# A change to a kernel

A Trainium2 kernel in raw Bass. Each change is traced through the code before it is run; then its result is given, and at the end why.

## The inputs

From the reference program:

~~~python
D_MODEL = 1024
BATCH = 1
SEQ = 1024
DEPTH = 1
DEC_BATCH = 8
DEC_SEQ = 8
PAST_LEN = 2048
PAGE_SIZE = 128
H_ATT = 8
DH_ATT = 64
H_IDX = 8
D_IDX = 64
TOPK_MAX = 256
Q_BLOCK = 128
LRU_W = 512
LRU_BLOCKS = 8
LRU_BS = LRU_W // LRU_BLOCKS
CONV_W = 4
LRU_C = 8.0
H_MEM = 4
DH_MEM = 128
N_MEM = 256
D_FF = 2816
N_BRANCH = 3
EPS = 1e-6
IN_SIZES = (H_ATT * DH_ATT, H_ATT * DH_ATT, H_ATT * DH_ATT, H_IDX * D_IDX, D_IDX, H_IDX,
            LRU_W, LRU_W, H_MEM * DH_MEM, N_BRANCH * D_MODEL)
D_IN = sum(IN_SIZES)
kernel_name = "hybrid_dsa_rglru_memxattn_macaron_step"
~~~

The reference program's inputs, by name, type and shape:

~~~text
x_prompt: float32 [1, 1024, 1024]
x_sample: float32 [8, 8, 1024]
cache_k: float32 [1, 160, 128, 8, 64]
cache_v: float32 [1, 160, 128, 8, 64]
cache_kidx: float32 [1, 160, 128, 64]
page_table: int32 [8, 16]
cache_mem_k: float32 [1, 8, 256, 4, 128]
cache_mem_v: float32 [1, 8, 256, 4, 128]
state_conv: float32 [1, 8, 3, 512]
state_h: float32 [1, 8, 512]
mem_prompt: float32 [1, 256, 1024]
norm_ffn1_g: float32 [1, 1024]
w_ffn1_in: float32 [1, 1024, 5632]
w_ffn1_out: float32 [1, 2816, 1024]
norm_mix_g: float32 [1, 1024]
w_in: float32 [1, 1024, 6728]
q_norm_g: float32 [1, 64]
k_norm_g: float32 [1, 64]
w_attn_o: float32 [1, 512, 1024]
conv_w: float32 [1, 4, 512]
conv_b: float32 [1, 512]
lru_wa: float32 [1, 8, 64, 64]
lru_ba: float32 [1, 512]
lru_wi: float32 [1, 8, 64, 64]
lru_bi: float32 [1, 512]
lru_lambda: float32 [1, 512]
w_lru_o: float32 [1, 512, 1024]
norm_mem_g: float32 [1, 1024]
w_mem_kv: float32 [1, 1024, 1024]
mem_q_norm_g: float32 [1, 128]
mem_k_norm_g: float32 [1, 128]
w_mem_o: float32 [1, 512, 1024]
w_out: float32 [1, 1024, 1024]
norm_ffn2_g: float32 [1, 1024]
w_ffn2_in: float32 [1, 1024, 5632]
w_ffn2_out: float32 [1, 2816, 1024]
~~~

## The kernel

This version passes the check below. Parts that the changes do not touch are left out, as marked.

~~~python
from contextlib import ExitStack, contextmanager
import numpy as np
import concourse.bass as bass
from concourse import mybir
F32 = mybir.dt.float32
F32R = mybir.dt.float32r
BF16 = mybir.dt.bfloat16
I32 = mybir.dt.int32
ALU = mybir.AluOpType
ACT = mybir.ActivationFunctionType
AX = mybir.AxisListType
P = 128
SEQ = 1024
DEC_B = 8
DEC_T = 8
NS = DEC_B * DEC_T
NT = SEQ + NS
D = 1024
KT = D // P
D_FF = 2816
H = 8
DH = 64
HD = H * DH
# ... lines 24 to 29 left out
N_MEM = 256
# ... lines 31 to 34 left out
TAKEN = -3e38
# ... lines 36 to 57 left out
    def sem(name):
        given.append(nc.alloc_semaphore(name=name))
        return given[-1]
# ... lines 61 to 65 left out
AT_C = AT_W + 9 * 4096
# ... lines 67 to 69 left out
AT_B = AT_END - 14592
def transposes_pe(pe, nc, jobs, ident, bank, ready, evicted, done):
    for n, job in enumerate(jobs):
        for sem, value in job["needs"]:
# ... lines 74 to 82 left out
def transposes_evict(eng, copy, jobs, which, bank, done, evicted):
    for n, job in enumerate(jobs):
        if n % 2 != which:
            continue
# ... lines 87 to 97 left out
class Operands:
# ... lines 99 to 104 left out
    def __init__(self, sem, mem, bank, bank_t, x, gain, ones, ident, tag, first_bank, small, hi_order=HI_ORDER, lo_order=LO_ORDER):
        self.bank, self.bank_t, self.x, self.gain, self.ones, self.ident = bank, bank_t, x, gain, ones, ident
# ... lines 107 to 114 left out
        self.root = mem.at(f"op_root{tag}", [P, 9], F32, small)
# ... lines 116 to 122 left out
    def act_table(self, act):
        act.wait_ge(self.eps_set, 1)
        act.activation(self.root[:, 8:9], self.eps[:, 0:1], ACT.Sqrt)
    def act_root(self, act, s, squares):
# ... lines 127 to 129 left out
        out = act.activation(self.root[:, first:full], squares[:, first:full], ACT.Sqrt, bias=self.eps[:, 0:1],
                             scale=1.0 / D)
        if last > full:
            out = act.activation(self.root[0:NS, full:last], squares[0:NS, full:last], ACT.Sqrt,
                                 bias=self.eps[0:NS, 0:1], scale=1.0 / D)
        out.then_inc(self.rooted, 1)
    def dve_invert(self, dve, s):
# ... lines 137 to 139 left out
        out = dve.reciprocal(self.root[:, first:full], self.root[:, first:full])
        if last > full:
            out = dve.reciprocal(self.root[0:NS, full:last], self.root[0:NS, full:last])
        out.then_inc(self.inverted, 1)
    def dve_diag(self, dve, s, tiles=None):
# ... lines 145 to 148 left out
        for t in tiles or range(first, last):
            w = TT[t][1]
            dve.tensor_scalar(self.diag[0:w, t - first, 0:w], self.ident[0:w, 0:w], self.root[0:w, t:t + 1], None,
# ... lines 152 to 235 left out
class Feed:
# ... lines 237 to 239 left out
    def __init__(self, sem, mem, bank, bank_t, ops, x, raw, w_hi, w_lo, w_in, w_out, tag, start=FIRST, turned=0):
        self.bank, self.bank_t, self.ops, self.x = bank, bank_t, ops, x
        self.start, self.turned = start, turned
# ... lines 243 to 313 left out
    def high_part(self, act, p):
# ... lines 315 to 330 left out
        act.copy(self.ring_hi[(p + self.turned) % self.RING], self.source(p)).then_inc(self.high, 1)
    def low_part(self, pool, p):
        pool.wait_ge(self.high, p + 1)
        pool.tensor_tensor(self.ring_lo[(p + self.turned) % self.RING], self.source(p), self.ring_hi[(p + self.turned) % self.RING].bitcast(F32),
                           ALU.subtract).then_inc(self.low, 1)
    def out_low_part(self, dve, i, n):
        p = PIECES * i + 2 * OPS + n
        dve.wait_ge(self.high, p + 1)
        dve.tensor_tensor(self.ring_lo[(p + self.turned) % self.RING], self.source(p), self.ring_hi[(p + self.turned) % self.RING].bitcast(F32),
                          ALU.subtract).then_inc(self.low_out, 1)
    def last_low_part(self, dve, i, t):
        p = PIECES * i + OPS * t + A22
        if i < self.ROUNDS:
            dve.wait_ge(self.high, p + 1)
            dve.tensor_tensor(self.ring_lo[(p + self.turned) % self.RING], self.source(p),
                              self.ring_hi[(p + self.turned) % self.RING].bitcast(F32),
# ... lines 347 to 376 left out
    def product(self, pe, g, n):
# ... lines 378 to 396 left out
        hi, lo = self.ring_hi[(p + self.turned) % self.RING], self.ring_lo[(p + self.turned) % self.RING]
# ... lines 398 to 400 left out
    def down(self, pe, i, hooks, after=None):
# ... lines 402 to 405 left out
        def part(j, c, r, start, stop):
            p = PIECES * i + 14 + 2 * (j // 4) + r
            hi, lo = self.ring_hi[(p + self.turned) % self.RING], self.ring_lo[(p + self.turned) % self.RING]
# ... lines 409 to 468 left out
    def on_act(self, act, hooks, first_highs):
        for i in range(self.ROUNDS):
# ... lines 471 to 500 left out
            if turn:
# ... lines 502 to 507 left out
                continue
# ... lines 509 to 537 left out
    def add(self, dve, i, j):
# ... lines 539 to 546 left out
        dve.scalar_tensor_tensor(to, self.bank_t[:, b:b + 2, 0:w], 0.5, to, ALU.mult, ALU.add).then_inc(self.x_added, 1)
# ... lines 548 to 666 left out
def decoder_step(nc, I, O):
    ctx = ExitStack()
    with ctx:
        mem = Memory(nc)
        bank_t = ctx.enter_context(nc.psum_tensor("bank", [P, 8, 512], F32))
        bank = [bank_t[:, b, :] for b in range(8)]
# ... lines 673 to 681 left out
        ident16 = mem.at("ident16", [P, P], BF16, AT_C + 1536)
# ... lines 683 to 689 left out
        bias = mem.at("bias", [P, 36 * P], BF16, AT_B)
# ... lines 691 to 697 left out
        with phase(nc) as sem:
            ops1 = Operands(sem, mem, bank, bank_t, x, column("g_ffn1", 0, KT), ones, ident, "_ffn1", 7, AT_C + 3808)
            feed1 = Feed(sem, mem, bank, bank_t, ops1, x, raw, w_hi, w_lo, I["w_ffn1_in"][0], I["w_ffn1_out"][0],
                         "_ffn1")
            (set_sp, set_between, set_pool, set_boxes, set_pe_hooks, set_act, set_act_hooks, set_dve,
             set_dve_hooks, set_first_highs) = setup_and_feed(nc, sem, mem, bank, feed1, x, ident, ones, ones_half, ident16, par, misc, I)
# ... lines 704 to 707 left out
            mix_sp, mix_pool, mix_pe, mix_act, mix_dve, mix_next, last_values = mixing_inputs(
                nc, sem, mem, bank, feed1, norm_mix, x, x_kept, h_hi, h_lo, raw, w_hi, w_lo, ident, I, O, scratch,
                bias, bias_s, rep, misc, column, m_hi, m_lo)
# ... lines 711 to 752 left out
        rq = mem.at("rq", [P, 8, 12], F32, AT_B - 512)
        with phase(nc) as sem:
            kh_sp, kh_pool, kh_pe, kh_act, kh_dve, kh_after = keys_and_heads(
                nc, sem, mem, bank, ident, ones, column, raw, w_hi, w_lo, qT, kT, qmT, mkT, mv, rq, I, O, scratch,
                mix_next, m_hi, m_lo, last_values)
            ops2 = Operands(sem, mem, bank, bank_t, x, column("g_ffn2", 0, KT), ones, ident, "_ffn2", 6, AT_C + 3904,
                            PLAIN_ORDER, PLAIN_ORDER)
            feed2 = Feed(sem, mem, bank, bank_t, ops2, x, raw, w_hi, w_lo, I["w_ffn2_in"][0], I["w_ffn2_out"][0],
# ... lines 761 to 763 left out
            att_sp, att_pool, att_pe, att_act, att_dve, att_prefetch, att_stack = attention(
                nc, sem, mem, bank, bank_t, ident, ident16, qT, kT, qmT, mkT, mv, rq, bias, bias_s, rep, I, O, mg_tail,
# ... lines 766 to 813 left out
def setup_and_feed(nc, sem, mem, bank, feed, x, ident, ones, ones_half, ident16, par, misc, I):
# ... lines 815 to 831 left out
    turned = sem("turned")
# ... lines 833 to 842 left out
    jobs = []
    for t, (t0, w) in enumerate(TT):
        for half in range(2):
            jobs.append(dict(
# ... lines 847 to 850 left out
    jobs[0]["needs"].append((made, 3))
    jobs.insert(8, dict(src=[prow[:, :]], dst=par[:, :], psum=lambda b: b[:, 0:N_ROWS],
# ... lines 853 to 856 left out
    def turn(pe, n):
        job = jobs[n]
# ... lines 859 to 867 left out
        mm.then_inc(turned, 1)
    def evict(eng, copy, n):
        job = jobs[n]
        eng.wait_ge(turned, n + 1)
        copy(job["dst"], job["psum"](slot(n))).then_inc(evicted if n < 9 else late_evicted, 1)
    def square(act, t):
# ... lines 874 to 878 left out
        act.activation(junk, xin[t][0:w, :].rearrange("p (k n) -> p k n", k=KT), ACT.Square,
                       accum_out=ssq[0:w, t:t + 1]).then_inc(squared, 1)
# ... lines 881 to 893 left out
    def on_pool(pool):
        pool.memset(ident[:, :], 0.0).then_inc(cleared, 1)
        pool.memset(ident16[:, :], 0.0).then_inc(cleared, 1)
        pool.memset(ones[:, :], 1.0).then_inc(made, 1)
        pool.wait_ge(cleared, 2)
        for m in (ident, ident16):
# ... lines 900 to 983 left out
    def constants(dve):
# ... lines 985 to 990 left out
        for e in range(2):
            dve.tensor_copy(misc["spread"][DH:DH + H, e * NS:(e + 1) * NS].rearrange("p (h t) -> p h t", h=H),
                            ident[DH:DH + H, DH:DH + H].unsqueeze(2).to_broadcast([H, H, DEC_T]))
# ... lines 994 to 1001 left out
def results(nc, sem, mem, bank, feed, x, ident, O):
    early = mem.at("rows_early", [P, D], F32, AT_A + 13312)
    rows = mem.at("rows", [P, 5, D], F32, AT_H)
    turned, evicted = sem("y_turned"), [sem("y_evicted_act"), sem("y_evicted_dve")]
# ... lines 1006 to 1014 left out
    def turn(pe, b, t, half):
# ... lines 1016 to 1018 left out
        mm.then_inc(turned, 1)
# ... lines 1020 to 1026 left out
    def late_evicted(eng, m):
        if by[m]:
            eng.wait_ge(evicted[1], sum(by[:m + 1]))
        else:
            eng.wait_ge(evicted[0], N0 + m + 1 - sum(by[:m + 1]))
    def late_turn(pe, m):
        for before in range(m - 1, -1, -1):
# ... lines 1034 to 1047 left out
    def act_hooks(act, i, t, n):
        if t == 0 and n == 2 and FROM <= i < FROM + N0:
# ... lines 1050 to 1052 left out
            act.wait_ge(turned, i - FROM + 1)
            act.copy(early[:, half * 512:(half + 1) * 512], bank[2][:, :]).then_inc(evicted[0], 1)
    def late_evict(eng, copy, m, me):
        t, half = LATE[m]
        w = TT[t][1]
        if by[m] == me:
            eng.wait_ge(turned, N0 + m + 1)
# ... lines 1060 to 1081 left out
class NormBehind:
# ... lines 1083 to 1146 left out
    def act_root(self, act, c):
# ... lines 1148 to 1150 left out
        act.activation(self.rs[:, t0:t0 + w], self.bank[c][:, 0:w], ACT.Sqrt, bias=self.eps[:, 0:1],
                       scale=1.0 / D).then_inc(self.rooted, 1)
# ... lines 1153 to 1203 left out
class Indexer:
    def __init__(self):
        self.order = [2, 3, 4, 5, 6, 7, "S"]
        window = {2: (15, 19), 3: (20, 27), 4: (29, 38), 5: (41, 53), 6: (55, 69), 7: (71, 87)}
        self.jobs = []
        self.slots = {}
        self.of_block = {}
        for i in self.order[:-1]:
            keys = (i + 1) * P
            mine = [(i, h, k0, min(512, keys - k0)) for h in range(H) for k0 in range(0, keys, 512)]
            a, b = window[i]
            self.of_block[i] = range(len(self.jobs), len(self.jobs) + len(mine))
            for n, job in enumerate(mine):
                self.slots.setdefault(a + n * (b - a) // len(mine), []).append(len(self.jobs))
                self.jobs.append(job)
# ... lines 1219 to 1224 left out
def bias_at(i):
    return i * (i + 1) // 2 * P
def mixing_inputs(nc, sem, mem, bank, feed, norm, x, x_kept, h_hi, h_lo, raw, w_hi, w_lo, ident, I, O, scratch, bias, bias_s, rep, misc, column, m_hi, m_lo):
# ... lines 1228 to 1255 left out
    qi_s = place("qi_s", [P, DEC_B, 2, H, DEC_T], F32, 2 * DEC_B * NS * 4)
    qi = place("qi", [P, 4, NT], F32, 4 * NT * 4)
    S = place("S", [P, 2, SEQ], F32, 2 * SEQ * 4)
# ... lines 1259 to 1261 left out
    kk_lo = place("kk_lo", [P, SEQ], F32R, SEQ * 4)
    qq = place("qq", [P, H, P], F32R, H * P * 4)
    kw_rows = place("kw_rows", [P, 9, DH + H], F32, 9 * (DH + H) * 4)
# ... lines 1265 to 1315 left out
    qq_by = qq[:, :, :].rearrange("p (j e) c -> p e j c", e=2)
# ... lines 1317 to 1499 left out
    def on_pe(pe):
# ... lines 1501 to 1510 left out
        def sample_dots(job):
            b = job % DEC_B
            pe.wait_ge(kx_copied, job + 1)
            if job == 0:
                pe.wait_ge(qi_placed, 2 * H)
# ... lines 1516 to 1541 left out
        def prompt_dots(m):
            i, h, k0, w = ix.jobs[m]
# ... lines 1544 to 1550 left out
            pe.matmul(out, qq[:, h, :], kk_hi[:, k0:k0 + w], start=True, stop=False)
            pe.matmul(out, qq[:, h, :], kk_lo[:, k0:k0 + w], start=False, stop=True).then_inc(dots, 1)
        def turn_v(n):
            j = units[n][1]
            pe.wait_ge(evicted, 3 * (n + 1))
            if j == 0:
                pe.wait_ge(relued, len(ix.jobs))
# ... lines 1558 to 1601 left out
        for q, (n, c) in enumerate(order):
# ... lines 1603 to 1620 left out
            if n == EARLY and c == 0:
# ... lines 1622 to 1627 left out
                pe.matmul(bank[7][:, 0:NS], misc["spread"][DH:DH + H, :],
                          kw[DH:DH + H, SEQ:NT], start=True, stop=True).then_inc(kw_turned, 1)
# ... lines 1630 to 1657 left out
    def on_act(act):
# ... lines 1659 to 1678 left out
        def evict(q):
# ... lines 1680 to 1703 left out
            elif kind == "v":
                if j == 0 and c == 0:
                    act.wait_ge(summed, len(ix.jobs))
# ... lines 1707 to 1716 left out
        def lru_sigmoids(j):
# ... lines 1718 to 1720 left out
            for m in range(6):
# ... lines 1722 to 1724 left out
                act.activation((gr, ig)[g][:, t0:t0 + w], bank[6 + m % 2][:, 0:w], ACT.Sigmoid,
                               bias=column(("ba", "bi")[g], j)).then_inc(gated, 1)
            act.wait_ge(lam, 2)
            act.wait_ge(gated, 6 * j + 6)
            act.activation(pw[:, :], gr[:, :], ACT.Exp, scale=sp4[:, 7, j:j + 1]).then_inc(powers, 1)
            act.activation(th[:, :], gr[:, :], ACT.Tanh, scale=sp4[:, 6, j:j + 1]).then_inc(powers, 1)
# ... lines 1731 to 1733 left out
        def memory_square(t):
# ... lines 1735 to 1738 left out
            act.activation(xp[:, 0:D], m_in(t), ACT.Square, accum_out=m_sum[:, t:t + 1]).then_inc(m_squared, 1)
        def memory_root():
            act.wait_ge(m_squared, 2)
            act.activation(m_sum[:, 2:4], m_sum[:, 0:2], ACT.Sqrt, bias=norm.eps[:, 0:1], scale=1.0 / D
                           ).then_inc(m_rooted, 1)
        def memory_scale():
            act.wait_ge(m_inverted, 1)
            for t in range(2):
                act.activation(m_in(t), m_in(t), ACT.Copy, scale=m_sum[:, 4 + t:5 + t]).then_inc(m_scaled, 1)
        def memory_high(g):
            act.wait_ge(m_turned, g + 1)
            for k in range(2):
                act.activation(m_hi[:, 2 * g + k, :], bank[6 + g % 2][:, k * N_MEM:(k + 1) * N_MEM], ACT.Copy,
                               scale=column("g_mem", 2 * g + k)).then_inc(m_high, 1)
# ... lines 1753 to 1772 left out
        for q, (n, c) in enumerate(order):
# ... lines 1774 to 1781 left out
            if n == EARLY and c == 0:
                for t, (a, rows) in enumerate(TT):
                    act.wait_ge(kw_turned, t + 1)
                    act.copy(kw_rows[0:rows, t, :], bank[3 + t % 4][0:rows, 0:DH + H]).then_inc(kw_copied, 1)
# ... lines 1786 to 1814 left out
            for m in ix.slots.get(q, []):
                w2 = ix.jobs[m][3]
# ... lines 1817 to 1820 left out
                i = ix.jobs[m][0]
                if m == ix.of_block[i][-1] and i < 7:
                    stack_high(i + 1)
            if (n, c) == (6, 0):
                act.wait_ge(lam, 1)
                act.activation(sp4[:, 1, :], sp4[:, 0, :], ACT.Exp, scale=-1.0).then_inc(lam1, 1)
# ... lines 1827 to 1853 left out
    def on_dve(dve):
# ... lines 1855 to 1861 left out
        scale = H ** -0.5 * DH ** -0.5
# ... lines 1863 to 1865 left out
        dve.tensor_scalar(kw_rows[:, 0:8, DH:DH + H], kw_rows[:, 0:8, DH:DH + H], scale, None,
# ... lines 1867 to 1869 left out
        for b in range(DEC_B):
            for e in range(2):
                rows = slice(e * NS, (e + 1) * NS)
                dve.scalar_tensor_tensor(wsel[rows, b, e, 8 * b:8 * b + 8], bank[7][rows, 8 * b:8 * b + 8], scale,
                                         misc["t8"][rows, :], ALU.mult, ALU.mult).then_inc(wsel_made, 1)
        for i in range(2):
            if i:
                dve.memset(bias[:, bias_at(i):bias_at(i) + i * P], 0.0)
            dve.tensor_copy(bias[:, bias_at(i) + i * P:bias_at(i + 1)], cb16[:, :])
        dve.wait_ge(kk_high, 1)
        dve.tensor_copy(kk_hi[DH:P, :], kk_hi[0:DH, :]).then_inc(kk_low, 1)
        for e in range(2):
            dve.tensor_tensor(kk_lo[e * DH:(e + 1) * DH, :], kw[0:DH, 0:SEQ], kk_hi[0:DH, :].bitcast(F32),
# ... lines 1883 to 1892 left out
        for h in range(H):
# ... lines 1894 to 1958 left out
        def scan(j):
            dve.wait_ge(driven, 2 * j + 2)
            a0 = pw[:, SEQ:NT].rearrange("p (b t) -> p b t", b=DEC_B)[:, :, 0]
            b0 = ig[:, SEQ:NT].rearrange("p (b t) -> p b t", b=DEC_B)[:, :, 0]
            then(dve.tensor_tensor(h0a[:, :], a0, par_columns(column("h0", 0, 32), j), ALU.mult))
            then(dve.tensor_tensor(b0, b0, h0a[:, :], ALU.add))
# ... lines 1965 to 1990 left out
        def add_head(i, m):
            _, h, k0, w = ix.jobs[m]
            dst = S[:, (i + 1) % 2, k0:k0 + w]
# ... lines 1994 to 1997 left out
            else:
                dve.wait_ge(summed, m - (ix.of_block[i][-1] + 1 - ix.of_block[i][0]) // H + 1)
# ... lines 2000 to 2017 left out
        for at_p, p in enumerate(ix.order):
# ... lines 2019 to 2022 left out
            for r_ in range(rounds):
# ... lines 2024 to 2027 left out
                after(dve.match_replace(scores, top8[0:rows, :], scores, TAKEN))
# ... lines 2029 to 2033 left out
            dst = bias_s[:, :] if p == "S" else bias[:, bias_at(p):bias_at(p + 1)]
            after(dve.tensor_scalar(dst, scores, BARRED * 1.25, BIG, ALU.is_gt, ALU.mult))
        dve.memset(rep[:, DEC_B * NS:DEC_B * NS + 16], 0.0)
        for b in range(DEC_B):
            dve.tensor_scalar(rep[:, b * NS:(b + 1) * NS].rearrange("p (h t) -> p h t", h=H),
                              t8[0:NS, :].unsqueeze(1).to_broadcast([NS, H, DEC_T]), b8[:, 8 * b:8 * b + 1], None,
                              ALU.mult)
    return on_sp, on_pool, on_pe, on_act, on_dve, (N + 2) % 3, last_values
def keys_and_heads(nc, sem, mem, bank, ident, ones, column, raw, w_hi, w_lo, qT, kT, qmT, mkT, mv, rq, I, O, scratch, first_slot, m_hi, m_lo, last_values):
# ... lines 2043 to 2136 left out
    def on_pe(pe):
        def w(which, u):
            return lambda k: which[:, place_of(u), k * P:(k + 1) * P]
        def keys(u):
# ... lines 2141 to 2186 left out
        keys(0)
        keys(1)
# ... lines 2189 to 2191 left out
        for u in range(2, 4):
            keys(u)
# ... lines 2194 to 2230 left out
    def on_act(act, first_stack):
# ... lines 2232 to 2275 left out
        for c, (t0, w_) in enumerate(CH):
            act.activation(ks[:, t0:t0 + w_], bank[c][0:KR, 0:w_], ACT.Sqrt, bias=eps[0:KR, 0:1]
# ... lines 2278 to 2296 left out
        for g in range(2):
            act.activation(mk_rs[:, 2 * g:2 * g + 2, :].rearrange("p h n -> p (h n)"), bank[g][:, :],
                           ACT.Sqrt, bias=eps[:, 0:1], scale=1.0 / P).then_inc(mk_rooted, 1)
# ... lines 2300 to 2305 left out
        act.activation(qr[:, :], qs[:, SEQ:NT], ACT.Sqrt, bias=eps[0:QR, 0:1]).then_inc(q_rooted, 1)
        copy_values(0)
        act.wait_ge(q_turned, 1)
        act.activation(qt[:, 0:8, :], bank[3][:, 0:8 * QR].rearrange("p (t h) -> p t h", h=QR), ACT.Sqrt,
                       bias=eps[:, 0:1]).then_inc(qt_rooted, 1)
# ... lines 2311 to 2316 left out
    def on_dve(dve):
# ... lines 2318 to 2358 left out
        dve.reciprocal(rq[:, :, :], qt[:, 0:8, :]).then_inc(rq_made, 1)
# ... lines 2360 to 2366 left out
    after = dict(keys_normed=(k_normed, 12), first_query=(q_gained, 1),
                 queries_gained=(q_gained, 8), sample_queries=(q_normed, 8), heads_summed=(summed, N),
                 products_done=(ready, 8), mem_values=(copied, 8), mem_rows_copied=(mk_copied, 2),
                 roots_made=(rq_made, 1), even_rows_stored=(stored[0], 64), odd_rows_stored=(stored[1], 64),
# ... lines 2371 to 2374 left out
def attention_plan():
    jobs = []
    for h in range(H):
        jobs += [("att", i, h) for i in (0, 7, 1, 6, 2, 5, 3, 4)] + [("mem", h % 2 * 4 + i, h // 2) for i in range(4)]
# ... lines 2379 to 2401 left out
    n = len(jobs)
    add("queries", 0)
    add("keys", 0)
    for s in range(n + 3):
        if s < n:
            add("scores", s)
        if 0 <= s - 3:
            kind, i, h = jobs[s - 3]
            if kind == "att" and i == 4 and h % 2 == 1:
# ... lines 2411 to 2418 left out
        if 0 <= s - 1 < n:
            kind, i, h = jobs[s - 1]
            blocks = i + 1 if kind == "att" else 2
            for g in range(0, blocks, 4):
                add("turn", s - 1, g, min(4, blocks - g))
        if s < n:
            add("exp", s)
            following = s // 12 + 1
            if s % 12 == 8 and following < H:
                add("keys", following)
            for e in slots[s % 12]:
                add(e[0], s // 12, *e[1:])
            if s % 12 == 7 and following < H:
                add("queries", following)
    return jobs, plan
def attention(nc, sem, mem, bank, bank_t, ident, ident16, qT, kT, qmT, mkT, mv, rq, bias, bias_s, rep, I, O, tail, heads):
    jobs, plan = attention_plan()
    at = AT_X + 8192
    def place(name, shape, dt, size):
        nonlocal at
        t = mem.at(name, shape, dt, at)
        at += (size + 31) // 32 * 32
        assert at <= AT_B - 512, (name, at - AT_B)
        return t
    GP, KG = 4, 3
    UP, GROUPS = PAGES + 2, PAGES // GP
    kt_two = mem.at("kt_two", [P, 2, GP, 4, P], F32, AT_H + 12 * NT * 4)
    v_ring = mem.at("v_ring", [P, UP, 512], F32, AT_W)
    vp = place("vp", [P, 2, 8, P], F32, 8192)
    qq = place("q_stack", [P, SEQ], F32R, 4096)
    kk_hi = place("k_high", [P, SEQ], F32R, 4096)
    kk_lo = place("k_low", [P, SEQ], F32R, 4096)
    kt_third = place("kt_third", [P, GP, 4, P], F32, 12288)
    kt_of = [kt_two[:, 0, :, :, :], kt_two[:, 1, :, :, :], kt_third[:, :, :, :]]
    pb = place("pb", [P, 2, SEQ], F32, 8192)
    pt = place("pt", [P, 8, P], F32, 4096)
    ps = place("ps", [P, PAST + DEC_T], F32, (PAST + DEC_T) * 4)
    pts = place("pts", [P, (PAGES + 1) * NS + 16], F32, ((PAGES + 1) * NS + 16) * 4)
    qbd = place("qbd", [P, DEC_B * NS + 16], F32, 2048 + 64)
    qbd4 = qbd[:, 0:DEC_B * NS].rearrange("p (b j n) -> p b j n", b=DEC_B, j=4)
    qmbd = place("qmbd", [P, DEC_B, 4, 32], F32, 4096)
    o_sb = place("o_sb", [P, 8, P], F32, 4096)
    o_m = place("o_m", [P, 4, P], F32, 2048)
    os_ = place("os", [P, P], F32, P * 4)
    om_ = place("om", [32, 512], F32, 2048)
    vn = place("vn", [DEC_T, 512], F32, 2048)
    mks = place("mks", [P, 4, N_MEM], F32, 4096)
    pm = mem.at("pm", [32, N_MEM], F32, AT_C + 2208)
    ptm = mem.at("ptm", [P, 2, 32], F32, AT_C + 2208 + 1024)
    stats = place("stats", [P, 16], F32, 64)
    nm, rsum, rinv, top = stats[:, 0:4], stats[:, 4:8], stats[:, 8:12], stats[:, 12:16]
    st = mem.at("st", [P, 8], F32, AT_C + 3552)
    table = mem.at("table2", [1, DEC_B * PAGES], I32, AT_C + 3584)
    turn_bank = [bank[4], bank[7]]
    table_in = sem("table_in")
    vp_in = [sem("vp_in0"), sem("vp_in1")]
    q_high, q_low, k_high, k_low = sem("stack_q_high"), sem("stack_q_low"), sem("stack_k_high"), sem("stack_k_low")
    k_in = [sem(f"k_in{i}") for i in range(KG)]
    mk_in = sem("mk_in")
    v_in = [sem(f"v_in{i}") for i in range(3)]
    vn_in = sem("vn_in")
# ... lines 2480 to 2485 stand in the diff
    used5, freed5 = sem("used5"), sem("freed5")
    tail_clear = sem("tail_clear")
    s_max, s_exp, s_inv, s_norm = sem("s_max"), sem("s_exp"), sem("s_inv"), sem("s_norm")
    m_max, m_exp, m_inv, m_norm = sem("m_max"), sem("m_exp"), sem("m_inv"), sem("m_norm")
    turn_of = {entry: turn for entry, turn in plan if turn is not None}
    use_of = {}
    for entry, _ in plan:
        if entry[0] in ("sc", "msc", "pv", "mpv"):
            use_of[entry] = len(use_of)
    last_of = {}
    for s_, job_ in enumerate(jobs):
        last_of[job_[0], job_[2] if job_[0] == "att" else s_ // 12] = s_
    def kept(s):
        what, i, h = jobs[s]
        if what == "att":
            return o_sb[:, i, h % 2 * DH:(h % 2 + 1) * DH]
        return o_m[:, i % 4, :]
    def root(s):
# ... lines 2504 to 2509 stand in the diff
        blocks = jobs[s][1] + 1 if jobs[s][0] == "att" else 2
        g = (blocks - 1) // 4 * 4
        return turn_of[("turn", s, g, blocks - g)]
    def turns_of(s):
        blocks = jobs[s][1] + 1 if jobs[s][0] == "att" else 2
        return [turn_of[("turn", s, g, min(4, blocks - g))] for g in range(0, blocks, 4)]
    def evict(eng, copy, me, entry, turn):
        if turn is None or turn % 2 != me:
            return
        b = turn_bank[me]
        eng.wait_ge(turned, turn + 1)
        kind = entry[0]
        if kind == "turn":
            _, s, g, w = entry
            if s >= 1:
                eng.wait_ge(valued, s)
            copy(pt[:, g:g + w, :], b[:, 0:w * P].rearrange("p (g n) -> p g n", n=P)).then_inc(evicted[me], 1)
        elif kind == "oturn":
            _, s, g = entry
            what, i, h = jobs[s]
            dst = qT[:, h // 2, g * 512:(g + 1) * 512] if what == "att" else qmT[:, h, (i - 3) * P:(i + 1) * P]
            copy(dst, b).then_inc(evicted[me], 1)
        elif kind == "pt":
            _, b_, g = entry
            if b_ >= 1:
                eng.wait_ge(used5, use_of[("pv", b_ - 1)] + 1)
            if g < 4:
                copy(pts[:, 4 * g * NS:(4 * g + 4) * NS].rearrange("p (g j c) -> p g j c", g=4, j=4),
                     b.rearrange("p (g j c) -> p g j c", g=4, j=4)[:, :, :, 0:16]).then_inc(evicted[me], 1)
            else:
                eng.wait_ge(tail_clear, 1)
                copy(pts[0:DEC_T, PAGES * NS:(PAGES + 1) * NS].rearrange("p (j c) -> p j c", j=4),
                     b[0:DEC_T, 0:P].rearrange("p (j c) -> p j c", j=4)[:, :, 0:16]).then_inc(evicted[me], 1)
        elif kind == "mpt":
            if entry[1] >= 1:
                eng.wait_ge(used5, use_of[("mpv", entry[1] - 1)] + 1)
            copy(ptm[:, :, :], b[:, 0:64].rearrange("p (g n) -> p g n", g=2)).then_inc(evicted[me], 1)
        elif kind == "ot":
            b_ = entry[1]
            for e in range(2):
                r, at = slice(e * DH, (e + 1) * DH), SEQ + 8 * b_
                src = b[r, 0:P].rearrange("p (j c) -> p j c", c=32)[:, :, 8 * e:8 * e + DEC_T]
# ... lines 2552 to 2557 left out
    def after_heads(eng, name):
        eng.wait_ge(*heads[name])
# ... lines 2560 to 2577 left out
    def on_sp(sp):
        v_rows = O["new_v_prompt"][0, 0].rearrange("(t p) h d -> p t (h d)", p=P)
        def values_of(j):
            if j == 0:
                after_heads(sp, "heads_summed")
            if j >= 2:
                sp.wait_ge(valued, last_of["att", 2 * j - 3] + 1)
# ... lines 2585 to 2595 left out
        for b in range(DEC_B):
# ... lines 2597 to 2606 left out
            else:
                after_heads(sp, "products_done")
            for v in range(UP):
# ... lines 2610 to 2614 left out
                    src = I["cache_mem_v"][0][b].rearrange("(t p) h d -> t p (h d)", p=P)[v - PAGES]
                sp.dma_start(v_ring[:, v, :], src).then_inc(v_in[v // 8], 16)
                if v == 0:
                    if b == 0:
                        after_heads(sp, "even_rows_stored")
                        after_heads(sp, "odd_rows_stored")
                    sp.dma_start(vn[:, :], O["new_v_sample"][0][b].rearrange("t h d -> t (h d)")
                                 ).then_inc(vn_in, 16)
            if b == 0:
                after_heads(sp, "mem_stored")
                sp.dma_start(mks[:, :, :], I["cache_mem_k"][0][b]).then_inc(mk_in, 16)
            keys_of(b, GROUPS - 1, pages)
    def on_pool(pool):
        after_heads(pool, "sample_queries")
        pool.memset(qbd[:, :], 0.0).then_inc(built0, 1)
        pool.memset(qmbd[:, :, :, :], 0.0).then_inc(built0, 1)
        pool.wait_ge(built0, 2)
        for j in range(4):
            for e in range(2):
                h = 2 * j + e
                r = slice(e * DH, (e + 1) * DH)
                if h:
                    pool.wait_ge(built, h)
                pool.tensor_copy(qbd4[r, :, j, e * 8:e * 8 + 8],
                                 qT[r, j, SEQ:NT].rearrange("p (b t) -> p b t", b=DEC_B)).then_inc(built, 1)
        pool.wait_ge(built, H)
        for h in range(H_MEM):
            pool.tensor_copy(qmbd[:, :, h, h * 8:h * 8 + 8],
                             qmT[:, h, SEQ:NT].rearrange("p (b t) -> p b t", b=DEC_B)).then_inc(built, 1)
    def on_pe(pe):
        after_heads(pe, "mem_rows_copied")
        after_heads(pe, "sample_queries")
        for entry, turn in plan:
            kind, s = entry[0], entry[1]
            if kind == "merge":
                tail.pe(pe, s)
            if turn is not None and turn >= 2:
                wait_turn(pe, turn - 2)
            if turn == 1 or kind == "values" and s == 0:
                after_heads(pe, "mem_values")
            tb = turn_bank[turn % 2] if turn is not None else None
            if kind == "scores":
# ... lines 2657 to 2663 stand in the diff
                    mm = pe.matmul(bank[b0][:, 0:N_MEM], qmT[:, h, i * P:(i + 1) * P], mkT[:, h, :],
                                   start=True, stop=True)
                else:
                    keys = (i + 1) * P
                    if i == 0:
                        pe.wait_ge(k_low, 2 * (h + 1))
                        pe.wait_ge(q_low, h + 1)
                    for c, k0 in enumerate(range(0, keys, 512)):
# ... lines 2672 to 2680 stand in the diff
                pe.wait_ge(exped, s + 1)
                for q in range(w):
                    mm = pe.transpose(tb[:, q * P:(q + 1) * P], pb[:, s % 2, (g + q) * P:(g + q + 1) * P],
                                      ident[:, :])
                mm.then_inc(turned, 1)
            elif kind == "values":
                what, i, h = jobs[s]
                for t in turns_of(s):
                    wait_turn(pe, t)
                if what == "att" and i == 0:
                    pe.wait_ge(vp_in[h // 2 % 2], 16 * (h // 4 + 1))
                if s >= 1:
                    pe.wait_ge(normed, s)
                if what == "att":
                    for j in range(i + 1):
                        mm = pe.matmul(bank[6][:, 0:DH], pt[:, j, :], vp[:, h // 2 % 2, j, h % 2 * DH:(h % 2 + 1) * DH],
                                       start=(j == 0), stop=(j == i))
                else:
                    for j in range(2):
                        mm = pe.matmul(bank[6][:, 0:P], pt[:, j, :], mv[:, j, h * P:(h + 1) * P],
                                       start=(j == 0), stop=(j == 1))
                mm.then_inc(valued, 1)
            elif kind == "oturn":
                pe.wait_ge(normed, s + 1)
                o = o_sb[:, 4 * entry[2]:4 * entry[2] + 4, :] if jobs[s][0] == "att" else o_m
                for q in range(4):
                    mm = pe.transpose(tb[:, q * P:(q + 1) * P], o[:, q, :], ident[:, :])
                mm.then_inc(turned, 1)
            elif kind == "sc":
                _, b, g = entry
                if use_of[entry]:
                    pe.wait_ge(freed5, use_of[entry])
                if b == 0 and g == 0:
                    pe.wait_ge(built, 12)
                w = 512 if g < 4 else DEC_T
                if g < GROUPS:
                    n = GROUPS * b + g
                    pe.wait_ge(k_in[n % KG], 16 * GP * (n // KG + 1))
                for j in range(4):
                    a = b * NS + 16 * j
                    pe.matmul(bank[5][32 * j:32 * j + 32, 0:w], rep[:, a:a + 32],
                              bias_s[:, g * 512:g * 512 + w], start=True, stop=False, tile_position=(0, 32 * j))
                for j in range(4):
                    a = (4 * b + j) * 16
                    to = bank[5][32 * j:32 * j + 32, 0:w]
                    if g < GROUPS:
                        keys = kt_of[n % KG][:, :, j, :]
                        to = to.rearrange("p (u n) -> p u n", u=GP)
                    else:
                        keys = kT[:, j, SEQ + 8 * b:SEQ + 8 * b + 8]
                    mm = pe.matmul(to, qbd[:, a:a + 32], keys, start=False, stop=True, tile_position=(0, 32 * j))
# ... lines 2732 to 2739 left out
            elif kind == "pt":
# ... lines 2741 to 2748 left out
                mm.then_inc(turned, 1)
# ... lines 2750 to 2766 left out
            elif kind == "ot":
                pe.wait_ge(s_norm, s + 1)
                pe.transpose(tb[:, 0:P], os_[:, :], ident[:, :]).then_inc(turned, 1)
            elif kind == "mpt":
# ... lines 2771 to 2773 left out
                mm.then_inc(turned, 1)
# ... lines 2775 to 2779 left out
                    mm = pe.matmul(bank[5][0:32, :], ptm[:, j, :], v_ring[:, PAGES + j, :], start=(j == 0),
                                   stop=(j == 1))
                mm.then_inc(used5, 1)
            elif kind == "mot":
                pe.wait_ge(m_norm, s + 1)
                for j in range(4):
                    mm = pe.transpose(tb[:, j * 32:(j + 1) * 32], om_[:, j * P:(j + 1) * P], ident[0:32, 0:32])
                mm.then_inc(turned, 1)
    def halves(h):
        e = h % 2
        return h // 2, slice(e * DH, (e + 1) * DH), slice((1 - e) * DH, (2 - e) * DH)
    def queries_high(act, h):
        j, rows, _ = halves(h)
        if h:
            act.wait_ge(scored, last_of["att", h - 1] + 1)
        if h == 1:
            after_heads(act, "queries_gained")
        act.copy(qq[rows, :], qT[rows, j, 0:SEQ]).then_inc(q_high, 1)
    def keys_high(act, h):
        j, rows, other = halves(h)
        act.copy(kk_hi[rows, :], kT[rows, j, 0:SEQ]).then_inc(k_high, 1)
        act.copy(kk_hi[other, :], kT[rows, j, 0:SEQ]).then_inc(k_high, 1)
    def first_stack(act):
        after_heads(act, "keys_normed")
        after_heads(act, "first_query")
        queries_high(act, 0)
        keys_high(act, 0)
    def on_act(act):
        for entry, turn in plan:
            kind, s = entry[0], entry[1]
            if kind == "merge":
                tail.act(act, s)
            if kind == "queries" and s > 0:
                queries_high(act, s)
            if kind == "keys" and s > 0:
                keys_high(act, s)
            evict(act, act.copy, 0, entry, turn)
            if kind == "exp":
                what, i, h = jobs[s]
                b0 = 2 * (s % 2)
                keys = (i + 1) * P if what == "att" else N_MEM
                act.wait_ge(maxed, s + 1)
                if s >= 2:
# ... lines 2823 to 2828 stand in the diff
            elif kind == "sc":
                _, b, g = entry
                w = 512 if g < 4 else DEC_T
                act.wait_ge(used5, use_of[entry] + 1)
                if b >= 1:
                    act.wait_ge(turned, turn_of[("pt", b - 1, 4)] + 1)
                act.copy(ps[:, g * 512:g * 512 + w], bank[5][:, 0:w]).then_inc(freed5, 1)
            elif kind == "soft":
                act.wait_ge(s_max, s + 1)
                if s >= 1:
                    act.wait_ge(s_inv, s)
                act.activation(ps[:, :], ps[:, :], ACT.Exp, bias=st[:, 0:1], accum_out=st[:, 1:2]).then_inc(s_exp, 1)
            elif kind == "msc":
                act.wait_ge(m_max, s + 1)
                if s >= 1:
                    act.wait_ge(turned, turn_of[("mpt", s - 1)] + 1)
                act.activation(pm[:, :], bank[5][0:32, 0:N_MEM], ACT.Exp, bias=st[0:32, 3:4],
                               accum_out=st[0:32, 4:5]).then_inc(m_exp, 1)
                act.wait_ge(m_exp, s + 1)
                act.sem_inc(freed5, 1)
    def on_dve(dve):
        def stack_low(h):
            j, rows, other = halves(h)
            dve.wait_ge(q_high, h + 1)
            dve.tensor_tensor(qq[other, :], qT[rows, j, 0:SEQ], qq[rows, :].bitcast(F32),
                              ALU.subtract).then_inc(q_low, 1)
            dve.wait_ge(k_high, 2 * h + 1)
            dve.tensor_tensor(kk_lo[rows, :], kT[rows, j, 0:SEQ], kk_hi[rows, :].bitcast(F32),
                              ALU.subtract).then_inc(k_low, 1)
# ... lines 2858 to 2863 stand in the diff
                tail.dve(dve, s)
            if kind == "keys":
                stack_low(s)
                if s == 0:
                    dve.memset(pts[:, PAGES * NS:(PAGES + 1) * NS + 16], 0.0).then_inc(tail_clear, 1)
            evict(dve, dve.tensor_copy, 1, entry, turn)
            if kind == "scores":
                what, i, h = jobs[s]
                b0 = 2 * (s % 2)
                keys = (i + 1) * P if what == "att" else N_MEM
# ... lines 2874 to 2882 stand in the diff
                what, i, h = jobs[s]
                w = DH if what == "att" else P
                dve.wait_ge(exped, s + 1)
                dve.reciprocal(rinv[:, s % 4:s % 4 + 1], rsum[:, s % 4:s % 4 + 1]).then_inc(inverted, 1)
                dve.wait_ge(valued, s + 1)
                dve.wait_ge(inverted, s + 1)
                if what == "att" and h >= 2 and h % 2 == 0 and i == 0:
                    dve.wait_ge(turned, turn_of[("oturn", last_of["att", h - 1], 1)] + 1)
                if what == "mem" and i % 4 == 0 and s >= 12:
                    dve.wait_ge(turned, turn_of[("oturn", last_of["mem", s // 12 - 1], 0)] + 1)
                if s == 0:
                    after_heads(dve, "even_rows_stored")
                    after_heads(dve, "odd_rows_stored")
                dve.tensor_scalar(kept(s), bank[6][:, 0:w], rinv[:, s % 4:s % 4 + 1], None, ALU.mult
                                  ).then_inc(normed, 1)
            elif kind == "smax":
                dve.wait_ge(freed5, use_of[("sc", s, 4)] + 1)
                if s >= 1:
                    dve.wait_ge(s_exp, s)
                dve.tensor_reduce(st[:, 0:1], ps[:, :], AX.X, ALU.max, negate=True).then_inc(s_max, 1)
            elif kind == "msc":
                dve.wait_ge(used5, use_of[entry] + 1)
                dve.tensor_reduce(st[0:32, 3:4], bank[5][0:32, 0:N_MEM], AX.X, ALU.max,
                                  negate=True).then_inc(m_max, 1)
            elif kind == "pv":
                dve.wait_ge(s_exp, s + 1)
                dve.reciprocal(st[:, 2:3], st[:, 1:2]).then_inc(s_inv, 1)
                dve.wait_ge(s_inv, s + 1)
                dve.wait_ge(used5, use_of[entry] + 1)
                if s >= 1:
                    dve.wait_ge(turned, turn_of[("ot", s - 1)] + 1)
                dve.tensor_scalar(os_[:, :], bank[5][:, 0:P], st[:, 2:3], None, ALU.mult).then_inc(s_norm, 1)
                dve.wait_ge(s_norm, s + 1)
                dve.sem_inc(freed5, 1)
            elif kind == "mpv":
                dve.wait_ge(m_exp, s + 1)
                dve.reciprocal(st[0:32, 5:6], st[0:32, 4:5]).then_inc(m_inv, 1)
                dve.wait_ge(m_inv, s + 1)
                dve.wait_ge(used5, use_of[entry] + 1)
                if s >= 1:
                    dve.wait_ge(turned, turn_of[("mot", s - 1)] + 1)
                dve.tensor_scalar(om_[:, :], bank[5][0:32, :], st[0:32, 5:6], None, ALU.mult).then_inc(m_norm, 1)
                dve.wait_ge(m_norm, s + 1)
                dve.sem_inc(freed5, 1)
    n_turns = sum(turn is not None for _, turn in plan)
    tail.bind(dict(
        keys_scored=(scored, last_of["att", H - 1] + 1),
        pages_used=(used5, use_of[("sc", DEC_B - 1, GROUPS)] + 1),
        values_used=(used5, use_of[("mpv", DEC_B - 1)] + 1),
        values_freed=(freed5, use_of[("mpv", DEC_B - 1)] + 1),
        before_last_exped=(exped, len(jobs) - 1), exped=(exped, len(jobs)), valued=(valued, len(jobs)),
        turned=(turned, n_turns), act_evicted=(evicted[0], (n_turns + 1) // 2), dve_evicted=(evicted[1], n_turns // 2)))
    return on_sp, on_pool, on_pe, on_act, on_dve, prefetch, first_stack
EARLY_PRODUCTS = 2
def merge(nc, sem, mem, bank, feed, x, raw, w_hi, w_lo, qT, qmT, x_kept, I, scratch):
    FOUR = 4 * NT * 4
    LATE = AT_X + 8192 + 45056
    o_hi = [mem.at(f"mo_hi{br}", [P, 4, NT], F32R, at) for br, at in enumerate((AT_H + 3 * FOUR, AT_A, AT_H))]
    o_lo = [mem.at(f"mo_lo{br}", [P, 4, NT], F32R, at) for br, at in enumerate((LATE, LATE + FOUR, AT_H + FOUR))]
    oy = mem.at("oy", [P, 4, NT], F32, AT_X + 16384)
    gate = mem.at("gate", [P, 2, NT], F32, LATE + 2 * FOUR)
    gated = mem.at("gated", [P, 2, CW], F32, LATE + 2 * FOUR + 2 * NT * 4)
    m = mem.at("m", [P, KT, NT], F32, AT_X)
    m_hi = mem.at("m_hi2", [P, KT, NT], F32R, AT_A)
    m_lo = mem.at("m_lo2", [P, KT, NT], F32R, AT_H + 2 * FOUR)
    x2 = mem.at("x2", [P, 4, 576], F32, AT_A + 2 * FOUR)
    WIDE = [(0, 512), (512, 288), (800, 288)]
    sq = [mem.at(f"mg_sq{c}", [P, w], F32, AT_A + at) for c, ((_, w), at) in enumerate(zip(WIDE, (62976, 65024, 66176)))]
    branches = [("w_lru_o", oy), ("w_attn_o", qT), ("w_mem_o", qmT)]
    gate_of = [1, 0, 2]
    order = [1, 3, 5, 0, 2, 4]
    of_attention = {}
    def after_attention(eng, name):
        eng.wait_ge(*of_attention[name])
    loaded = [sem(f"mg_loaded{i}") for i in range(3)]
    high, low, ready = sem("mg_high"), sem("mg_low"), sem("mg_ready")
    y_in, gate_in = sem("y_in"), [sem("gate_in0"), sem("gate_in1")]
    o_high, o_low = sem("o_high"), sem("o_low")
    taken, added = sem("mg_taken"), sem("mg_added")
    m_high, m_low, done = sem("m_high"), sem("m_low"), sem("wo_done")
    x_in = [sem(f"x_in{i}") for i in range(4)]
    w_out = I["w_out"][0].rearrange("(k p) n -> p k n", p=P)
    N1, N2 = 12, 2 * KT
    N = N1 + N2
    ITEMS = 6 * N1
    def ready_after(n):
        return 6 * (n + 1) if n < N1 else ITEMS + last_of[n - N1] + 1
    ops = feed.ops
    squared, added_squares, summed = sem("mg_squared"), sem("mg_added_squares"), sem("mg_summed")
    SPREAD = 6
    ss = [mem.at(f"mg_ss{s}", [P, 2 * w], F32, AT_A + at) for s, ((_, w), at) in enumerate(zip(HV, (56064, 44032)))]
    outs = [(j, 0) for j in range(KT)] + [(j, c) for j in range(KT) for c in (1, 2)]
    unit_of = [j + (KT if c else 0) for j, c in outs]
    last_of = [max(i for i, u_ in enumerate(unit_of) if u_ == u) for u in range(N2)]
    def on_sp(sp):
# ... lines 2978 to 2985 left out
        after_attention(sp, "keys_scored")
# ... lines 2987 to 2990 left out
        for n in range(N):
            if n >= 3:
                sp.wait_ge(low, n - 2)
            if n >= N1:
# ... lines 2995 to 3001 left out
                if u >= 4:
                    sp.wait_ge(done, last_of[u - 4] + 1)
                t0, w = HV[late]
                sp.dma_start(x2[:, u % 4, 0:2 * w], x_kept[:, j, t0:t0 + 2 * w]).then_inc(x_in[u % 4], 16)
                continue
# ... lines 3007 to 3027 left out
    def branch_product(pe, q):
# ... lines 3029 to 3033 left out
        if q in (2, 3, 4, 5):
            after_attention(pe, ("values_freed", "before_last_exped", "exped", "act_evicted")[q - 2])
# ... lines 3036 to 3174 left out
    def on_dve(dve):
        def split(br):
            if br == 1:
                after_attention(dve, "turned")
# ... lines 3179 to 3285 left out
OUTS = [("y_prompt", (1, SEQ, D)), ("y_sample", (DEC_B, DEC_T, D)), ("new_k_prompt", (1, 1, SEQ, H, DH)),
        ("new_v_prompt", (1, 1, SEQ, H, DH)), ("new_kidx_prompt", (1, 1, SEQ, DH)),
        ("new_mem_k_prompt", (1, 1, N_MEM, H_MEM, P)), ("new_mem_v_prompt", (1, 1, N_MEM, H_MEM, P)),
        ("new_conv_prompt", (1, 1, 3, LRU_W)), ("new_h_prompt", (1, 1, LRU_W)),
        ("new_k_sample", (1, DEC_B, DEC_T, H, DH)), ("new_v_sample", (1, DEC_B, DEC_T, H, DH)),
# ... lines 3291 to 3301 left out
    I = {name: nc.dram_tensor(f"in_{name}", a.shape, mybir.dt.from_np(a.dtype), kind="ExternalInput").ap()
         for name, a in arrays.items()}
# ... lines 3304 to 3307 left out
~~~

## The check

Each version is built for the chip and then run in the instruction-level simulator with its race detector on. The run must end, and the outputs must be finite and agree with the reference within bounds. A version can fail by a data race, a semaphore race, a deadlock, NaN or inf, wrong values, a read of memory that it has not written, or a refusal by the build. The simulator fills memory that was never written with NaN and refuses most reads of bytes that still belong to an earlier tile.

## Change 1, to the kernel above

~~~diff
--- before.py
+++ after.py
@@ -2480,6 +2480,7 @@
     built0, built = sem("qbd_zero"), sem("qbd_built")
     scored, topped, maxed = sem("scored"), sem("topped"), sem("maxed")
     exped, inverted = sem("exped"), sem("inverted")
+    root_negated = sem("root_negated")
     valued, normed = sem("valued"), sem("normed")
     turned = sem("turned2")
     evicted = [sem("turn_act"), sem("turn_dve")]
@@ -2504,6 +2505,8 @@
         what, i, h = jobs[s]
         at_h = h if what == "att" else H + h
         return rq[:, i, at_h:at_h + 1]
+    def scores_read(s):
+        return (maxed, s + 1) if jobs[s][0] == "att" else (exped, s + 1)
     def wait_turn(eng, turn):
         eng.wait_ge(evicted[turn % 2], turn // 2 + 1)
     def last_turn(s):
@@ -2657,7 +2660,7 @@
                 what, i, h = jobs[s]
                 b0 = 2 * (s % 2)
                 if s >= 2:
-                    pe.wait_ge(exped, s - 1)
+                    pe.wait_ge(*scores_read(s - 2))
                 if what == "mem":
                     if s == 8:
                         after_heads(pe, "queries_gained")
@@ -2672,9 +2675,7 @@
                         w = min(512, keys - k0)
                         out = bank[b0 + c][:, 0:w]
                         pe.matmul(out, qq[:, i * P:(i + 1) * P], kk_hi[:, k0:k0 + w], start=True, stop=False)
-                        pe.matmul(out, qq[:, i * P:(i + 1) * P], kk_lo[:, k0:k0 + w], start=False, stop=False)
-                        mm = pe.matmul(out, ident16[:, :], bias[:, bias_at(i) + k0:bias_at(i) + k0 + w], start=False,
-                                       stop=True)
+                        mm = pe.matmul(out, qq[:, i * P:(i + 1) * P], kk_lo[:, k0:k0 + w], start=False, stop=True)
                 mm.then_inc(scored, 1)
             elif kind == "turn":
                 _, s, g, w = entry
@@ -2823,6 +2824,10 @@
                     act.wait_ge(turned, last_turn(s - 2) + 1)
                 if s >= 4:
                     act.wait_ge(inverted, s - 3)
+                if what == "att":
+                    act.activation(pb[:, s % 2, 0:keys], pb[:, s % 2, 0:keys], ACT.Exp, bias=nm[:, s % 4:s % 4 + 1],
+                                   scale=-1.0, accum_out=rsum[:, s % 4:s % 4 + 1]).then_inc(exped, 1)
+                    continue
                 act.activation(pb[:, s % 2, 0:keys], bank_t[:, b0:b0 + 2, :].rearrange("p b n -> p (b n)")[:, 0:keys],
                                ACT.Exp, bias=nm[:, s % 4:s % 4 + 1], scale=root(s),
                                accum_out=rsum[:, s % 4:s % 4 + 1]).then_inc(exped, 1)
@@ -2858,6 +2863,8 @@
             dve.wait_ge(k_high, 2 * h + 2)
             dve.tensor_tensor(kk_lo[other, :], kT[rows, j, 0:SEQ], kk_hi[rows, :].bitcast(F32),
                               ALU.subtract).then_inc(k_low, 1)
+        after_heads(dve, "roots_made")
+        dve.tensor_scalar(rq[:, :, 0:H], rq[:, :, 0:H], -1.0, None, ALU.mult).then_inc(root_negated, 1)
         for entry, turn in plan:
             kind, s = entry[0], entry[1]
             if kind == "merge":
@@ -2874,9 +2881,18 @@
                 dve.wait_ge(scored, s + 1)
                 if s >= 4:
                     dve.wait_ge(exped, s - 3)
+                if what == "att":
+                    if s == 0:
+                        dve.wait_ge(root_negated, 1)
+                    if s >= 2:
+                        dve.wait_ge(turned, last_turn(s - 2) + 1)
+                    dve.tensor_tensor_reduce(pb[:, s % 2, 0:keys], bank_t[:, b0:b0 + 2, :].rearrange(
+                        "p b n -> p (b n)")[:, 0:keys], bias[:, bias_at(i):bias_at(i) + keys], root(s),
+                        -TAKEN, ALU.add, ALU.min, nm[:, s % 4:s % 4 + 1]).then_inc(maxed, 1)
+                    continue
                 dve.tensor_reduce(top[:, s % 4:s % 4 + 1], bank_t[:, b0:b0 + 2, :].rearrange(
                     "p b n -> p (b n)")[:, 0:keys], AX.X, ALU.max, negate=True).then_inc(topped, 1)
-                dve.wait_ge(topped, s + 1)
+                dve.wait_ge(topped, sum(job_[0] == "mem" for job_ in jobs[:s + 1]))
                 dve.tensor_tensor(nm[:, s % 4:s % 4 + 1], top[:, s % 4:s % 4 + 1], root(s),
                                   ALU.mult).then_inc(maxed, 1)
             elif kind == "values":
~~~

### Trace

1. The hunks in order.
   - A semaphore `root_negated` is added.
   - `scores_read(s)` is added: `maxed` for "att" jobs, `exped` for "mem" jobs.
   - PE "scores": the wait before reusing banks `b0`, `b0+1` (0-1 or 2-3) becomes `scores_read(s - 2)`.
   - PE "scores": the `ident16`/`bias` matmul goes, and the `kk_lo` matmul takes `stop=True`.
   - ACT "exp": for att it runs in place on `pb[:, s % 2]`, scale -1, bias `nm`.
   - DVE start: `rq[:, :, 0:H]` is negated in place.
   - DVE "scores": for att one `tensor_tensor_reduce` reads PSUM and `bias`, and writes `pb` and `nm`. The `topped` wait counts mem jobs only.

2. Values. Is the result the same? Before, the value was exp(root·(score+bias) − root·max). Now `pb` = (score+bias)·(−root), and `nm` is its minimum, which is −max. ACT computes exp(−pb + nm), which is exp(root·(score+bias) − max). The minimum is seeded with `-TAKEN` = 3e38, which never wins. This assumes that the scale precedes the reduction; the Trainium skill does not describe this instruction's argument order. Its operands fit: one PSUM input, one SBUF input, fp32 SBUF outputs, and a [P,1] scalar.

3. `rq`. Are any mem roots negated? Columns 0..7 are att (H=8) and 8..11 are mem, so mem stays positive. The negation follows `roots_made`. The first job is att, and `if s == 0: dve.wait_ge(root_negated, 1)` orders the scalar read that the Trainium skill warns can be stale on one engine. ACT uses `root(s)` for mem only. Closed.

4. Counts. Jobs 0-7 are att and 8-11 mem, twelve per head, 96 in all. At s=8 `topped` becomes 1 and the wait is 1; at s=20 the fifth mem job waits 5. At s=95 it waits 32. `maxed` still rises once per job in DVE order. Closed.

5. Score banks. At s=2 PE waits `maxed` ≥ 1, so DVE has read job 0's scores, which lie in bank 0. At s=10 (mem) PE waits on job 8 with `exped` ≥ 9, so ACT has read its bank. At s=12 it waits `exped` ≥ 11 for job 10. ACT no longer reads PSUM for att, so releasing after `maxed` is enough.

6. `pb`. DVE now writes it earlier. Prior contents are job s−2's, read by its transposes; `dve.wait_ge(turned, last_turn(s - 2) + 1)` covers these, and PE had waited `exped` before them. ACT reads after `maxed` ≥ s+1. `nm[s % 4]` was last read by exp s−4, covered by `exped` ≥ s−3. Closed.

7. Does the new DVE wait close a cycle? The plan puts "turn" of job s−2 in step s−1, before "scores" s in step s. That turn needs exp s−2 (step s−2), which needs DVE scores s−2. All are earlier in the plan, so this wait points backwards. No cycle is found.

8. `bias` has changed reader: PE before, DVE now. Which waits protect its bytes from later writers? The merge tail receives `keys_scored=(scored, last_of["att", H - 1] + 1)`. For h=7 the att jobs are s=84..91, so the value is 92. Once PE's score for s=91 was complete, PE had finished with `qq`, `kk_hi`, `kk_lo` and also `bias`. Now `scored` = 92 is the event that lets DVE begin reading `bias` for s=91: `dve.wait_ge(scored, s + 1)`.

9. What does the tail place over `bias`? In `attention`, `place` starts at AT_X+8192. Up to `pt` the bytes are 8192+3·4096+12288+8192+4096 = 45056. The rest is 8224+4416+2112+4096+4096+2048+512+2048+2048+4096+64 = 33760. The end is AT_X+87008, and the assert gives AT_B ≥ AT_X+87520. In `merge`, LATE = AT_X+53248 and FOUR = 17408, so `gate` occupies AT_X+88064 to AT_X+96768. `bias` takes 36·128·2 = 9216 bytes from AT_B. The base constants are left out, so AT_B has only this lower bound in print.

10. Can AT_B be near that bound? `sq` ends at AT_A+67328. If AT_A follows the 34816-byte `x`/`m` at AT_X, that is AT_X+102144, and AT_END−14592 from there is AT_X+87552. The `bias` range would then be AT_X+87552 to AT_X+96768, ending exactly where `gate` ends. The sum of regions, 4·17408 for AT_H, 36864 for AT_W, about 4000 for AT_C and 102144, is about 212640 bytes, just under the 208 KiB that the Trainium skill calls usable. This layout is inferred, but it fits closely: `gate` reuses `bias`.

11. The overlap for s=91: i=4, `bias_at(4)` = 1280 elements, bytes 2560..3840 of `bias`, or, in that inferred layout, AT_X+90112..91392. `gate[:, 0]` covers AT_X+88064..92416, so it contains them.

12. Who writes `gate`, and when? The semaphores `gate_in` mark DMA loads, and `on_sp` has `after_attention(sp, "keys_scored")` followed by lines that are left out. `oy` at AT_X+16384 covers the stacks and part of `kt_third`, so it needs the pages also; `gate` over `bias` needs only `keys_scored`. SP is released by `scored` = 92, the same increment as DVE's read. No printed line makes SP wait for `maxed` ≥ 92, and the diff leaves `tail.bind` unchanged. The DMA and the DVE read are then unordered. DVE also waits on `turned` and may lag further.

13. Remaining places. `tail` regions over `pb` (`mo_hi1` at AT_A) wait for `valued` in ACT's `split`, which follows the last transposes of `pb`. `kk`/`qq` are still finished by `scored`. The bf16 `bias` was written by DVE in the earlier phase, before the first read. Nothing else opens.

14. Weighing. Arithmetic, counts, banks and `pb` close. The riskiest access is the moved read of `bias`: its release to the tail is still PE's `scored`, which now comes before the read. The location and the `gate` DMA rest partly on left-out lines, but the printed sizes agree. The forecast is a data race between the tail's load of `gate` and the last att job's `tensor_tensor_reduce`; a refusal of the new instruction is the lesser risk.

Verdict before the run: it fails with a data race (chance of passing: 27 in 100).

### Result

The version failed with a data race.

~~~text
RaceCondition: Single-core race (core 0)
WRITE(gate_143_22470) without proper synchronization with prior op READ(bias_18_66) which is DVE instruction #2392, but this WRITE is only synchronized with DVE instructions through #2390. The current op is SDMA packets on HWDGE queue of SP (qSPDynamicHW) engines 0,1,2,3,4,5,6,7,8,9,10,11,12,13,14,15 (#594 on engine 0).
Prior Instruction I-42395 : DVE TENSOR_TENSOR_REDUCE_ADD_MIN wait:S[turned2]>=188 out=[dt.float32@pb_161_22488_set:[[2048, 128], [1, 512]], dt.float32@stats_175_22502_set+2:[[16, 128], [1, 1]]] in=[dt.float32@bank_set:[[4096, 128], [1, 512]], dt.bfloat16@bias_18_66_set+768:[[4608, 128], [1, 512]], 300000000000000000000000000000000000000, dt.float32@rq_100_22427_set+43:[[96, 128], [1, 1]]] isa_opcode=174 verify=True op_name=TENSOR_TENSOR_REDUCE_ADD_MIN rd1_en=True subdim=0 shape=CustomDveShape.TTSS imm2=0.0 row=1 perf_max=0 stateful=False 
Current Instruction I-24983 :  SP DMACopy out=[dt.float32@gate_143_22470_set:[[2176, 128], [1, 1088]]] in=[dt.float32@kept_g_set+1114112:[[1088, 128], [1, 1088]]] queue=qSPDynamicHW mode=Copy oob_is_err=True cce_op=AluOpType.bypass single_packet=False ant_dge_precooked=True  update:S[gate_in0]+=16
~~~

## Trying a fix

Step 12 found it. Bias offset 768 and root offset 43 mean i=3, h=7, hence s=90, DVE #2392; SP's `gate` DMA is ordered only through #2390. The release must count DVE's reads: `maxed` at 92 also covers s=91 and follows `scored`, so `keys_scored` serves every waiter.

~~~diff
--- before.py
+++ after.py
@@ -2943,5 +2943,5 @@
     n_turns = sum(turn is not None for _, turn in plan)
     tail.bind(dict(
-        keys_scored=(scored, last_of["att", H - 1] + 1),
+        keys_scored=(maxed, last_of["att", H - 1] + 1),
         pages_used=(used5, use_of[("sc", DEC_B - 1, GROUPS)] + 1),
         values_used=(used5, use_of[("mpv", DEC_B - 1)] + 1),
~~~

`maxed` rises once per job on DVE, so 92 means that both late `bias` reads are complete. DVE waits `scored` first, so PE's reads of the stacks stay covered. The event needs only plan entries up to scores 91, which the old release also needed on PE, so a deadlock is unlikely. The main remaining risk is a hidden fault: the scale order of `tensor_tensor_reduce`, or a left-out tail line that reuses other bytes. Chance of passing: 85 in 100.

The patched version passed the check.

The pass confirms that the late `bias` reads are ordered before SP's load, and that nothing hidden fails in the check; the patched version was not run on a chip. The patch cures the fault and keeps the whole change. SP's loads behind `keys_scored` now also wait for the DVE work between `scored` 92 and `maxed` 92. The line of `on_sp` that loads `gate` is left out; that `keys_scored` releases it is borne out by the pass, since the patch changes only that event.

## Why change 1 failed

A write needs synchronization with the prior read of the same bytes, as the message says. In the passing kernel `scored` at 92 followed PE's last `ident16`/`bias` matmul, so it covered `bias` too.

A chip can be harmed: nothing orders the DMA after the DVE read, and a late read would add bytes of `gate`, read as bf16, as bias (not run).

The trace in hindsight. The forecast was right. Steps 8 and 12 decided it.

Step 14 is too narrow in "the last att job's `tensor_tensor_reduce`": that read is unordered, but the reported one is the last but one. Steps 8 and 11 follow s=91 alone; s=90 is open as well, because PE's scores of s=91 wait through `scores_read(89)` only for `maxed` ≥ 90. For i=3 the bytes are 1536 to 2560 of `bias`.

Steps 9, 10 and 12 rested on left-out constants and left-out `on_sp` lines, and step 10's layout was a guess. The result settles that `gate` overlaps `bias` and that SP's DMA is unordered with the read. It also settles that the build accepted the new instruction; the patched version keeps it and its values pass.

To carry over. When a buffer's read moves to another engine, find every later reuse of those bytes and check that it is ordered, through one semaphore or a chain of them, after the completion of every read by the new reader that may still be open; here these are the reads of the last two att jobs.
